# A change to a kernel

A Trainium2 kernel in Tile for eight cores. Each change is traced through the code before it is run; then its result is given, and at the end why.

## The inputs

From the reference program:

~~~python
D_MODEL = 2048
BATCH = 1
SEQ = 256
DEPTH = 1
GRID_W = 64
CTX_LEN = 256
RET_HEADS = 8
RET_DK = 128
RET_DV = 128
RET_CHUNK = 128
RET_W = RET_HEADS * RET_DV
MLA_HEADS = 8
MLA_Q_LORA = 512
MLA_KV_LORA = 256
MLA_NOPE = 128
MLA_ROPE = 64
MLA_DV = 128
MLA_W = MLA_HEADS * MLA_DV
Q_BLOCK = 128
MIX_W = RET_W + MLA_W
IN_SIZES = (RET_HEADS * RET_DK, RET_HEADS * RET_DK, RET_W, RET_W, MLA_Q_LORA, MLA_KV_LORA, MLA_ROPE)
IN_W = sum(IN_SIZES)
N_GROUPS = 4
EXPERTS_PER_GROUP = 8
TOP_K = 2
D_EXPERT = 512
ROPE_BASE = 10000.0
EPS = 1e-6
DEEPNORM_ALPHA = (2.0 * DEPTH) ** 0.25
DEEPNORM_BETA = (8.0 * DEPTH) ** -0.25
F32 = jnp.float32
kernel_name = 'hybrid_retention_mla_hmoe_diffusion_block'
~~~

The reference program's inputs, by name, type and shape, before any split over the cores:

~~~text
x: bfloat16 [1, 256, 2048]
c: bfloat16 [1, 2048]
ctx: bfloat16 [1, 256, 2048]
c_ctx: bfloat16 [2048]
w_ada: bfloat16 [1, 2048, 12288]
b_ada: bfloat16 [1, 12288]
w_in: bfloat16 [1, 2048, 4928]
ret_decay: bfloat16 [1, 2, 8]
ret_gn_w: bfloat16 [1, 1024]
mla_q_norm: bfloat16 [1, 512]
mla_kv_norm: bfloat16 [1, 256]
w_uq: bfloat16 [1, 512, 1536]
w_ukv: bfloat16 [1, 256, 2048]
w_o: bfloat16 [1, 2048, 2048]
ln1_w: bfloat16 [1, 2048]
ln1_b: bfloat16 [1, 2048]
router_group_w: bfloat16 [1, 2048, 4]
router_group_b: bfloat16 [1, 4]
router_expert_w: bfloat16 [1, 4, 2048, 8]
router_expert_b: bfloat16 [1, 4, 8]
expert_w_gate: bfloat16 [1, 4, 8, 2048, 512]
expert_w_up: bfloat16 [1, 4, 8, 2048, 512]
expert_w_down: bfloat16 [1, 4, 8, 512, 2048]
ln2_w: bfloat16 [1, 2048]
ln2_b: bfloat16 [1, 2048]
~~~

## The kernel

This version passes the check below. Parts that the changes do not touch are left out, as marked.

~~~python
import numpy as np
from concourse import mybir
from contextlib import ExitStack
import concourse.bass as bass
from concourse.kernels.custom_comms.mesh import (
    tile_mesh_allgather_device as allgather, tile_mesh_alltoall_device as alltoall)
from concourse.replica_groups import get_cc_xor_peer_info
G = [list(range(8))]
ALL = ("core_a", "core_b", "hbm")
BF, F16, F32 = mybir.dt.bfloat16, mybir.dt.float16, mybir.dt.float32
AF = mybir.ActivationFunctionType
OP = mybir.AluOpType
EPS = 1e-6
ALPHA = 2.0 ** 0.25
D = 2048
C = 64
RING = 20
RING2 = 9
FETCH = (10, 1, 8, 2, 48)
def input_shard_spec():
    return {
        "w_uq": (None, None, ALL), "w_ukv": (None, None, ALL),
        "ret_decay": (None, None, ALL), "ret_gn_w": (None, ALL),
    }
def rope_tables():
    pos = np.arange(256)
    rows, cols = pos // 64, pos % 64
    def table(width):
        half = width // 2
        fr = 10000.0 ** (-np.arange(0, half, 2, dtype=np.float32) / half)
        cs, sn = [], []
        for p in (rows, cols):
            a = p[:, None].astype(np.float32) * fr[None].astype(np.float32)
            cs += [np.cos(a)]
            sn += [np.sin(a)]
        return np.concatenate(cs, 1), np.concatenate(sn, 1)
    c1, s1 = table(128)
    c2, s2 = table(64)
    t = np.concatenate([c1, s1, c2, s2], 1).astype(np.float32)
    return np.ascontiguousarray(t.reshape(2, 128, 192).transpose(1, 0, 2)).astype(np.float16)
def kernel(tc, ins, outs):
    nc = tc.nc
    V, A, P, T, S = nc.vector, nc.scalar, nc.gpsimd, nc.tensor, nc.sync
# ... lines 44 to 58 left out
    with ExitStack() as top:
# ... lines 60 to 66 left out
        def ps(dt=F32):
            return psp.tile([128, 512 if dt == F32 else 1024], dt, name="ps", tag="ps")
        def warm(n):
            for _ in range(n):
                w_ = ps()
                T.matmul(out=w_[:], lhsT=id16, rhs=k16[:, 0:512], start=True, stop=True)
        bulk = []
        small = []
        def load(o, i, ahead=3, after=None):
            ins_ = S.dma_start(out=o, in_=i)
            if len(bulk) >= ahead:
                tc.add_manual_dep(ins_.ins, bulk[-ahead].ins.name, mybir.DependencyInfo(
                    mybir.DependencyClass.Sync, mybir.DependencyReason.DATA), reason="pace")
            if after is not None:
                tc.add_manual_dep(ins_.ins, after.ins.name, mybir.DependencyInfo(
                    mybir.DependencyClass.Sync, mybir.DependencyReason.DATA), reason="behind the exchange")
            bulk.append(ins_)
            if small:
                o, i = small.pop(0)
                S.dma_start(out=o, in_=i)
            return ins_
        def load_ada(pool, part, after=None):
            ts = []
            for hf in range(2):
                t = (pool.tile([128, 8, 256], BF, name="ada%d%d" % (part, hf), offset=4096 * (1 + 2 * part + hf)) if pool is pa
                     else wtile([128, 8, 256]))
                src = ins["w_ada"][0, :, bass.ds(pid * 256 + 2048 * part, 256)].rearrange("(p k) c -> p k c", p=128)
                load(t[:], src[:, 8 * hf:8 * hf + 8, :], after=None if hf else after)
                ts.append(t)
            return ts
        xc = pa.tile([64, 2048], BF, name="xc", offset=0)
        cc = sb.tile([128, 2, 16], BF, name="cc")
        k16 = sb.tile([128, 512], F16, name="k16")
        sel = sb.tile([32, 15, 128], F16, name="csel")
        ropec = p1.tile([128, 2, 192], F16, name="ropec")
        brow = sb.tile([6, 256], BF, name="brow")
# ... lines 103 to 111 left out
        wlx = pa.tile([128, 16, 104], BF, name="wlx", offset=45056)
        load(wlx[:], i=ins["w_in"][0, :, bass.ds(pid * 104 + 4096, 104)].rearrange("(k p) c -> p k c", p=128))
        wlc = pa.tile([128, 16, 40], BF, name="wlc", offset=48384)
        load(wlc[:], ins["w_in"][0, :, bass.ds(pid * 40 + 4608, 40)].rearrange("(k p) c -> p k c", p=128))
        wuq = p1.tile([128, 4, 192], BF, name="wuq")
        load(wuq[:], ins["w_uq"][0].rearrange("(p k) c -> p k c", p=128))
        wukv = p1.tile([128, 2, 256], BF, name="wukv")
# ... lines 119 to 122 left out
        mhalf = sb.tile([128, 8], F32, name="mhalf")
        P.memset(mhalf[:], -0.5)
        dec = p1.tile([128, 2], BF, name="dec")
        P.dma_start(out=dec[:], in_=ins["ret_decay"].rearrange("a b c -> a (b c)").broadcast_to([128, 2]))
        nrm = p1.tile([128, 6], BF, name="nrm")
        P.dma_start(out=nrm[:, 0:4], in_=ins["mla_q_norm"][0].rearrange("(p k) -> p k", p=128))
        P.dma_start(out=nrm[:, 4:6], in_=ins["mla_kv_norm"][0].rearrange("(p k) -> p k", p=128))
        P.dma_start(out=ropec[:], in_=c_rope[:, :, :])
        one16 = sb.tile([128, 128], F16, name="one16")
        P.memset(one16[:], 1.0)
        dmat = p1.tile([128, 512], F32, name="dmat")
# ... lines 134 to 142 left out
        P.tensor_copy(sel[0:8, 7:15], id16[0:8, 0:8].unsqueeze(2).broadcast_to([8, 8, 128]))
        def rstd(o, var_eps, n):
            P.tensor_tensor(out=o, in0=var_eps, in1=mhalf[:o.shape[0], 0:n], op=OP.pow)
        KS = 128.0 ** -0.5
        dd, dm = [], []
        dmm = p1.tile([128, 2, 512], F32, name="dmm", tag="dmm")
        for sgn in (0, 1):
            a_ = p1.tile([128, 512], F32, name="dd%d" % sgn, tag="pe%d" % sgn)
# ... lines 151 to 155 left out
        lg = p1.tile([128, 6], F32, name="lg")
        V.scalar_tensor_tensor(out=lg[:, 0:2], in0=dec[:], scalar=-1.0, in1=dec[:], op0=OP.mult, op1=OP.min)
        A.activation(out=lg[:, 2:4], in_=lg[:, 0:2], func=AF.Exp)
        A.activation(out=lg[:, 2:4], in_=lg[:, 2:4], func=AF.Ln, bias=1.0)
        sc = pa.tile([128, 2, 16], F32, name="sc", offset=26784)
        sth = pa.tile([128, 2, 16], F32, name="sth", offset=26912)
        sh = sb.tile([128, 16, 2, 2], F16, name="sh")
        A.activation(out=sth[:], in_=cc[:], func=AF.Tanh, scale=0.5)
        st6 = pa.tile([64, 4, 6], F32, name="st6", offset=26624)
        for j in range(4):
            V.bn_stats(out=st6[:, j, :], in_=xc[:, 512 * j:512 * j + 512])
        mv = pa.tile([64, 4], F32, name="mv", offset=26752)
        V.bn_aggr(out=mv[:, 0:2], in_=st6[:])
        V.tensor_scalar(out=mv[:, 1:2], in0=mv[:, 1:2], scalar1=EPS, scalar2=None, op0=OP.add)
        rstd(mv[:, 2:3], mv[:, 1:2], 1)
        xn = pa.tile([64, 2048], F16, name="xn", offset=20480)
        xto = pa.tile([128, 16, 64], F16, name="xto", offset=24576)
        pt = ps(F16)
        for hf in range(2):
            hs = slice(1024 * hf, 1024 * hf + 1024)
            V.tensor_scalar(out=xn[:, hs], in0=xc[:, hs], scalar1=mv[:, 0:1], scalar2=mv[:, 2:3],
                            op0=OP.subtract, op1=OP.mult)
            for k in range(8 * hf, 8 * hf + 8):
                T.transpose(out=pt[:, 64 * k:64 * k + 64], in_=xn[:, 128 * k:128 * k + 128], identity=id16[:64, :64])
            o_ = xto[:, 8 * hf:8 * hf + 8].rearrange("p k t -> p (k t)")
            if hf:
                pin = V.tensor_copy(o_, pt[:, 512:1024])
            else:
                A.copy(out=o_, in_=pt[:, 0:512])
        xtg = pa.tile([128, 8, 16, 64], F16, name="xtg", offset=28672)
        V.scalar_tensor_tensor(out=sc[:], in0=sth[:], scalar=1.0, in1=cc[:], op0=OP.add, op1=OP.mult)
        V.tensor_scalar(out=sc[:], in0=sc[:], scalar1=0.5, scalar2=None, op0=OP.mult)
        V.tensor_copy(sh[:, :, 0, :].rearrange("p k s -> p s k"), sc[:])
        V.tensor_tensor(out=sh[:, :, 1, :].rearrange("p k s -> p s k"), in0=sc[:],
                        in1=sh[:, :, 0, :].rearrange("p k s -> p s k"), op=OP.subtract)
        V.tensor_scalar(out=lg[:, 0:2], in0=dec[:], scalar1=0.0, scalar2=None, op0=OP.min)
        V.tensor_tensor(out=lg[:, 0:2], in0=lg[:, 0:2], in1=lg[:, 2:4], op=OP.subtract)
        nlg = p1.tile([128, 4], F32, name="nlg")
        V.tensor_scalar(out=nlg[:, 0:1], in0=lg[:, 1:2], scalar1=-1.0, scalar2=None, op0=OP.mult)
        V.tensor_scalar(out=nlg[:, 2:4], in0=lg[:, 0:2], scalar1=256.0, scalar2=None, op0=OP.mult)
        dk = p1.tile([128, 4, 256], F32, name="dk")
        dkc, dkx = dk[:, 0:2].rearrange("p a b -> p (a b)"), dk[:, 2:4].rearrange("p a b -> p (a b)")
        A.activation(out=dd[0][:], in_=dd[0][:], func=AF.Exp, scale=lg[:, 0:1])
        A.activation(out=dd[1][:], in_=dd[1][:], func=AF.Exp, scale=nlg[:, 0:1])
        dtmp = p1.tile([128, 512], F32, name="dtmp")
        A.activation(out=dkc, in_=dmat[:], func=AF.Exp, scale=lg[:, 0:1], bias=nlg[:, 2:3])
        A.activation(out=dtmp[:], in_=dmat[:], func=AF.Exp, scale=nlg[:, 0:1], bias=nlg[:, 3:4])
        id32 = sb.tile([128, 128], F32, name="id32")
        blk32 = sb.tile([128, 128], F32, name="blk32")
# ... lines 205 to 209 left out
        bcol = sb.tile([128, 6, 2], F32, name="bcol")
        V.tensor_copy(bcol[:].rearrange("p j h -> p h j"), pb_[:, 0:12].rearrange("p (h j) -> p h j", h=2))
        def ada_mm(dst, ts, h, n):
            for k in range(16):
                T.matmul(out=dst, lhsT=ts[k // 8][:, k % 8, 128 * h:128 * h + 128],
                         rhs=sh[:, k, :, 0:n], start=k == 0, stop=k == 15)
        mo = pa.tile([128, 2, 2, 2], F32, name="mo", offset=27040)
# ... lines 217 to 226 left out
        modg = pa.tile([128, 8, 2, 2, 2], F32, name="modg", offset=50944)
# ... lines 228 to 238 left out
        xa = sb.tile([128, 512], F32, name="xa")
        A.activation(out=xa[:], in_=px[:], func=AF.Copy, scale=ALPHA)
        win = pa.tile([128, 16, 512], BF, name="win", offset=53248)
        def load_win(hf, after):
            for j, c0 in enumerate((par * 1024 + pair * 256 + 1024, par * 3072 + pair * 256)):
                load(after=after, o=win[:, 8 * hf:8 * hf + 8, 256 * j:256 * j + 256],
                     i=ins["w_in"][0, 1024 * hf:1024 * hf + 1024, bass.ds(c0, 256)].rearrange("(k p) c -> p k c", p=128))
        load_win(0, mo_in)
        xm = pa.tile([128, 16, 2, 256], F16, name="xm", offset=69632)
        eng = "VAVVAVPVVAVVAVPVVAVVAVPVVAVVAVPV"
        for k in range(16):
            for s in range(2):
# ... lines 251 to 254 left out
                if e_ == "A":
                    A.activation(out=o_, in_=i_, func=AF.Identity, bias=shf, scale=scl)
                else:
                    (V if e_ == "V" else P).tensor_scalar(out=o_, in0=i_, scalar1=scl, scalar2=shf, op0=OP.mult, op1=OP.add)
        rope = p1.tile([128, 2, 384], F32, name="rope")
# ... lines 260 to 270 left out
        lat = pa.tile([128, 288], F16, name="lat", offset=49664)
# ... lines 272 to 280 left out
        lx = p1.tile([128, 2, 832], F16, name="lx", tag="lx")
        lc = p1.tile([128, 2, 320], F16, name="lc")
        cnk = p1.tile([128, 2048], F16, name="cnk", tag="t8a")
        cn = cnk[:, 0:1024].rearrange("p (a b) -> p a b", a=2)
        kn = cnk[:, 1024:2048].rearrange("p (a b) -> p a b", a=4)
        ckt = p1.tile([128, 2048], F16, name="ckt", tag="t8b")
        cnt = ckt[:, 0:1024].rearrange("p (a b) -> p a b", a=4)
        knt = ckt[:, 1024:2048].rearrange("p (a b) -> p a b", a=2)
        qp = p1.tile([128, 2, 64], F16, name="qp")
        kp = p1.tile([128, 2, 64], F16, name="kp")
# ... lines 291 to 297 left out
        def do_rope(dst, src, th, n, nh, c0, s0):
            w = 4 * nh
            ct = rope[:, th, c0:c0 + w].unsqueeze(1).broadcast_to([128, n, w])
            t1 = p1.tile([128, 256], F32, name="rp1")
            t2 = p1.tile([128, 256], F32, name="rp2")
# ... lines 303 to 311 left out
        nrmf = p1.tile([128, 6], F32, name="nrmf")
        A.copy(out=nrmf[:], in_=nrm[:])
        V.tensor_tensor(out=dkx, in0=dd[0][:], in1=dm[0], op=OP.mult)
        V.tensor_tensor(out=dd[1][:], in0=dd[1][:], in1=dm[1], op=OP.mult)
        V.tensor_tensor(out=dkx, in0=dkx, in1=dd[1][:], op=OP.add)
        V.tensor_tensor(out=dkc, in0=dkc, in1=dtmp[:], op=OP.add)
        V.tensor_scalar(out=dkc, in0=dkc, scalar1=KS, scalar2=None, op0=OP.mult)
        gnw = p1.tile([128, 128], BF, name="gnw")
        lrow = p1.tile([4, 4, 512], BF, name="lrow")
        rb = sb.tile([32, 36], BF, name="rb")
# ... lines 322 to 326 left out
        rwg = sb.tile([128, 4, 4, 4], BF, name="rwg")
        rwe = sb.tile([128, 4, 4, 4, 8], BF, name="rwe")
# ... lines 329 to 333 left out
        kvc = [ps(), ps()]
        def main_x(hf, th):
            for k in range(8 * hf, 8 * hf + 8):
                T.matmul(out=qkvg[th][:], lhsT=xm[:, k, 0, 128 * th:128 * th + 128], rhs=win[:, k, :],
                         start=k == 0, stop=k == 15)
        def main_c(hf, th):
            for k in range(8 * hf, 8 * hf + 8):
                T.matmul(out=kvc[th][:, 0:256], lhsT=xm[:, k, 1, 128 * th:128 * th + 128],
                         rhs=win[:, k, 0:256], start=k == 0, stop=k == 15)
# ... lines 343 to 348 left out
        def do_rope(dst, src, ct, st, n, w):
            t1 = p1.tile([128, 256], F32, name="rp1")
            t2 = p1.tile([128, 256], F32, name="rp2")
            t1v = t1[:, 0:n * w].rearrange("p (n w) -> p n w", n=n)
            t2v = t2[:, 0:n * w].rearrange("p (n w) -> p n w", n=n)
            V.tensor_tensor(out=t1v, in0=src, in1=ct, op=OP.mult)
            f = w // 4
            for a in range(2):
                v = [x.rearrange("p n (h a f) -> p n h a f", h=2, a=2) for x in (t2v, src, st)]
                for i in range(n) if n * 2 > 4 else [slice(0, n)]:
                    V.tensor_tensor(out=v[0][:, i, :, a, :], in0=v[1][:, i, :, 1 - a, :], in1=v[2][:, i, :, a, :], op=OP.mult)
            V.tensor_tensor(out=dst, in0=t1v, in1=t2v, op=OP.add)
        ss = p1.tile([128, 6], F32, name="ss")
        junk = p1.tile([128, 512], F32, name="junk", tag="pe1")
        junk2 = p1.tile([128, 512], F32, name="junk2", tag="pe0")
# ... lines 364 to 368 left out
        for i in (4, 5, 2, 3):
            s_, n = srcs[i]
            A.activation(out=junk[:, 0:n], in_=s_, func=AF.Square, accum_out=ss[:, i:i + 1])
        V.tensor_scalar(out=ss[:, 0:2], in0=ss[:, 0:2], scalar1=1.0 / 512, scalar2=EPS, op0=OP.mult, op1=OP.add)
        rs = p1.tile([128, 6], F32, name="rs")
        rstd(rs[:, 0:2], ss[:, 0:2], 2)
        do_rope(kp[:], lx[:, :, 768:832], rope[:, :, 256:320], rope[:, :, 320:384], 2, 64)
        V.tensor_scalar(out=ss[:, 2:6], in0=ss[:, 2:6], scalar1=1.0 / 256, scalar2=EPS, op0=OP.mult, op1=OP.add)
        rstd(rs[:, 2:6], ss[:, 2:6], 4)
        for i in (0, 1, 4, 5, 2, 3):
            s_, n = srcs[i]
            if i in (0, 1, 4):
                V.tensor_scalar(out=cn[:, i] if i < 2 else kn[:, i - 2], in0=s_, scalar1=rs[:, i:i + 1], scalar2=None, op0=OP.mult)
            else:
                A.activation(out=kn[:, i - 2], in_=s_, func=AF.Copy, scale=rs[:, i:i + 1])
        pha.close()
        ring = phr.enter_context(tc.sbuf_pool(name="ring", bufs=1, reuse_waits="tile"))
# ... lines 386 to 388 left out
        def wtile(shape):
            o = order[slot[0]]
            pool, o = (ring, o) if o < RING else (rings[0], o - RING)
            t = pool.tile(shape, BF, name="ew%d" % slot[0], offset=4096 * o)
            slot[0] += 1
            return t
        rings = []
        ada25 = [load_ada(ring, j, lat_in if j == 2 else None) for j in (2, 3, 4)]
        wo = p1.tile([128, 2, 2048], BF, name="wo")
# ... lines 398 to 428 left out
        def fetch(n, after=None):
            i = len(bulk)
            for _, _ in zip(range(n), stream):
                pass
            if after is not None:
                tc.add_manual_dep(bulk[i].ins, after.ins.name, mybir.DependencyInfo(
                    mybir.DependencyClass.Sync, mybir.DependencyReason.DATA), reason="behind the exchange")
        fetch(FETCH[0])
        def mod_cols(j, ts):
            p_ = ps()
            for h in range(2):
                ada_mm(p_[:, 2 * h:2 * h + 2].unsqueeze(2), ts, h, 1)
            c_ = sb.tile([128, 2], F32, name="mc%d" % j)
            pv_ = p_[:, 0:4].rearrange("p (h l) -> p h l", h=2)
            V.tensor_tensor(out=c_[:], in0=pv_[:, :, 0], in1=bcol[:, j], op=OP.add)
            if j == 4:
                V.scalar_tensor_tensor(out=c_[:], in0=c_[:], scalar=1.0, in1=pv_[:, :, 1], op0=OP.add, op1=OP.add)
            else:
                V.tensor_tensor(out=c_[:], in0=c_[:], in1=pv_[:, :, 1], op=OP.add)
            return c_
        mrg = p1.tile([8, 4, 256], F32, name="mrg")
        def mod_rows(cols, name):
            n = len(cols)
            mrow = p1.tile([1, 1024], F32, name=name, tag="t8a")
            for i2 in range(0, n, 2):
                p_ = ps()
                for i in range(i2, min(n, i2 + 2)):
                    for h in range(2):
                        o0 = 256 * (i - i2) + 128 * h
                        T.transpose(out=p_[0:1, o0:o0 + 128], in_=cols[i][:, h:h + 1], identity=id32[:])
                w_ = 256 * min(2, n - i2)
                A.copy(out=mrow[:, 256 * i2:256 * i2 + w_], in_=p_[0:1, 0:w_])
            return mrow
        def spread(row, name):
            hl = p1.tile([8, 2, 256], F16, name="hl" + name)
            P.tensor_copy(hl[:, 0], row)
            P.tensor_tensor(out=hl[:, 1], in0=row, in1=hl[:, 0], op=OP.subtract)
            p_ = ps()
            for b in range(2):
                for l in range(2):
                    T.matmul(out=p_[:, 256 * b:256 * b + 256], lhsT=sel[0:8, 5 + b], rhs=hl[:, l], start=l == 0, stop=l == 1)
            t = sb.tile([128, 512], F32, name=name)
            A.copy(out=t[:], in_=p_[:])
            return t[:]
        def spread_ln(i):
            pw_ = ps()
            T.matmul(out=pw_[:], lhsT=sel[0:4, 4], rhs=lrow[:, i], start=True, stop=True)
            t = sb.tile([128, 512], BF, name="lnw%d" % i)
            A.copy(out=t[:], in_=pw_[:])
            lnw.append(t)
        lnw = []
        def transposed(i):
            pc = ps(F16)
            if i == 0:
# ... lines 483 to 486 left out
                for k in range(4):
                    if k % 2:
                        A.activation(out=cnt[:, k], in_=pc[:, 256 * k:256 * k + 256], func=AF.Copy, scale=nrmf[:, k:k + 1])
                    else:
                        V.tensor_scalar(out=cnt[:, k], in0=pc[:, 256 * k:256 * k + 256], scalar1=nrmf[:, k:k + 1],
                                        scalar2=None, op0=OP.mult)
            else:
                for k in range(2):
                    for t4 in (2, 3, 0, 1):
                        T.transpose(out=pc[:, 512 * k + 128 * t4:512 * k + 128 * t4 + 128],
                                    in_=kn[:, t4].rearrange("p (f k) -> p k f", k=2)[:, k], identity=id16)
                A.activation(out=knt[:, 0], in_=pc[:, 0:512], func=AF.Copy, scale=nrmf[:, 4:5])
                V.tensor_scalar(out=knt[:, 1], in0=pc[:, 512:1024], scalar1=nrmf[:, 5:6], scalar2=None, op0=OP.mult)
        ev = p1.tile([128, 2, 2, 3, 128], F16, name="ev", tag="dmm")
        ex = p1.tile([128, 2, 2, 3, 128], F16, name="ex")
# ... lines 502 to 520 left out
        kpt = p1.tile([64, 512], F16, name="kpt")
# ... lines 522 to 524 left out
        A.copy(out=kpt[:], in_=ppk[:64, 0:512])
# ... lines 526 to 531 left out
        qn = p1.tile([128, 256], F16, name="qn")
# ... lines 533 to 536 left out
        kno = p1.tile([128, 512], F16, name="kno")
# ... lines 538 to 540 left out
        A.copy(out=kno[:], in_=pkn[:])
        ppe = ps(F16)
        qpt = p1.tile([64, 256], F16, name="qpt")
# ... lines 544 to 546 left out
        qk = p1.tile([128, 2, 2, 128], F16, name="qk")
        sg = p1.tile([128, 2, 128], F32, name="sg")
        tg = p1.tile([128, 2, 128], F32, name="tg")
        def rope_main(th):
            A.activation(out=tg[:, th], in_=ex[:, 1, th, 1], func=AF.Tanh, scale=0.5)
            do_rope(qk[:, th], ex[:, 0, th, 0:2],
                    rope[:, th, 0:128].unsqueeze(1).broadcast_to([128, 2, 128]),
                    rope[:, th, 128:256].unsqueeze(1).broadcast_to([128, 2, 128]), 2, 128)
        pp = p1.tile([128, 2, 512], F16, name="pp")
        SCL = 192.0 ** -0.5
        psc = [ps(), ps()]
        mxs, pes = [], []
        def scores(th):
            T.matmul(out=psc[th][:], lhsT=qn[:, 128 * th:128 * th + 128], rhs=kno[:], start=True, stop=False)
            T.matmul(out=psc[th][:], lhsT=qpt[:, 128 * th:128 * th + 128], rhs=kpt[:], start=False, stop=True)
            mx = p1.tile([128, 8], F32, name="mx", tag="mx%d" % th)
            V.tensor_reduce(out=mx[:, 0:1], in_=psc[th][:], axis=mybir.AxisListType.X, op=OP.max)
            V.tensor_scalar(out=mx[:, 1:2], in0=mx[:, 0:1], scalar1=-SCL, scalar2=None, op0=OP.mult)
            pe_ = p1.tile([128, 512], F32, name="pe_", tag="pe%d" % th)
            A.activation(out=pe_[:], in_=psc[th][:], func=AF.Exp, scale=SCL, bias=mx[:, 1:2], accum_out=mx[:, 2:3])
            mxs.append(mx)
            pes.append(pe_)
# ... lines 569 to 575 left out
        for th in range(2):
            V.reciprocal(out=mxs[th][:, 3:4], in_=mxs[th][:, 2:3])
            V.tensor_scalar(out=pp[:, th], in0=pes[th][:], scalar1=mxs[th][:, 3:4], scalar2=None, op0=OP.mult)
        pq = ps(F16)
# ... lines 580 to 584 left out
        qkt = p1.tile([128, 768], F16, name="qkt")
        A.copy(out=qkt[:], in_=pq[:, 0:768])
        vm = p1.tile([128, 4, 128], F16, name="vm")
# ... lines 588 to 592 left out
        A.copy(out=vm[:].rearrange("p a b -> p (a b)"), in_=pv[:])
        ppt = ps(F16)
        pt_s = p1.tile([128, 4, 256], F16, name="pt_s")
# ... lines 596 to 599 left out
        at = p1.tile([128, 4, 256], F16, name="at")
# ... lines 601 to 607 left out
        A.copy(out=pt_s[:].rearrange("p a b -> p (a b)"), in_=ppt[:])
# ... lines 609 to 616 left out
        mixT = p1.tile([128, 2, 256], F16, name="mixT")
# ... lines 618 to 620 left out
        A.copy(out=mixT[:, 1], in_=pat[:, 0:256])
        ret = p1.tile([128, 2, 128], F16, name="ret")
        m2 = p1.tile([128, 2, 4], F32, name="m2")
        on = p1.tile([128, 2, 128], F32, name="on")
        for th in range(2):
            s6 = p1.tile([128, 6], F32, name="s6", tag="s6%d" % th)
            V.bn_stats(out=s6[:], in_=po[:, 128 * th:128 * th + 128])
            V.bn_aggr(out=m2[:, th, 0:2], in_=s6[:])
        V.tensor_scalar(out=m2[:, :, 2], in0=m2[:, :, 1], scalar1=EPS, scalar2=None, op0=OP.add)
        rstd(m2[:, :, 3], m2[:, :, 2], 2)
        for th in range(2):
            V.scalar_tensor_tensor(out=on[:, th], in0=po[:, 128 * th:128 * th + 128], scalar=m2[:, th, 0:1], in1=sg[:, th],
                                   op0=OP.subtract, op1=OP.mult)
        for th in range(2):
            V.tensor_scalar(out=ret[:, th], in0=on[:, th], scalar1=m2[:, th, 3:4], scalar2=None, op0=OP.mult)
        mcols += [mod_cols(4, ada25[2]), mod_cols(5, ada25[3])]
        pr = ps(F16)
        for th in range(2):
            T.transpose(out=pr[:, 128 * th:128 * th + 128], in_=ret[:, th], identity=id16)
        V.tensor_copy(mixT[:, 0], pr[:, 0:256])
        mrow = mod_rows(mcols, "mrow")
        part = p1.tile([128, 4, 2, 512], F16, name="part")
        recv = p1.tile([128, 4, 2, 512], F16, name="recv", tag="t8b")
        g2b = sb.tile([128, 4, 512], F16, name="g2b")
        g2h = sb.tile([8, 256], F16, name="g2h")
        def spread_gate2(q):
            pg2 = ps()
            for b in range(2):
                T.matmul(out=pg2[:, 256 * b:256 * b + 256], lhsT=sel[0:8, 7 + 2 * q + b], rhs=g2h[:], start=True, stop=True)
            A.copy(out=g2b[:, q], in_=pg2[:])
        with tc.collective(replica_groups=G, shared_outs=[mrg[:], recv[:]], sems=5, stream="wo") as cc_:
            i1 = cc_.remote_dma_broadcast_einops(mrg[:].rearrange("r j c -> r (j c)"), mrow[:],
                                                 remote_sem=cc_.sems[0], repeat="R p f -> S (R p) f")
            i2 = []
            for n in range(4):
                for th in range(2):
                    pw = ps()
                    for j in range(2):
                        T.matmul(out=pw[:], lhsT=mixT[:, j, 128 * th:128 * th + 128], rhs=wo[:, j, 512 * n:512 * n + 512],
                                 start=j == 0, stop=j == 1)
                    if th % 2:
                        pin = A.copy(out=part[:, n, th], in_=pw[:])
                    else:
                        V.tensor_copy(part[:, n, th], pw[:])
                i2.append(cc_.remote_dma_broadcast_einops(recv[:, n], part[:, n], remote_sem=cc_.sems[1 + n],
                                                          rearrange="R (S tl) th c -> S (R tl) th c", sizes={"tl": 16}))
                if n == 0:
                    fetch(FETCH[1], pin)
            cc_.wait_inc(cc_.sems[0], i1, acquire=[mrg[:]])
            gate1 = spread(mrg[:, 0], "gate1")
            spread_ln(0)
            for i in range(1, 4):
                spread_ln(i)
            mix = ps()
            for n in range(4):
                cc_.wait_inc(cc_.sems[1 + n], i2[n], acquire=[recv[:, n]])
                for th in range(2):
                    T.matmul(out=mix[32 * n:32 * n + 32, :], lhsT=sumk[:, 32 * th:32 * th + 32], rhs=recv[:, n, th],
                             start=th == 0, stop=th == 1, skip_group_check=True, tile_position=(0, 32 * n))
            shift2, scale2 = spread(mrg[:, 1], "shift2"), spread(mrg[:, 2], "scale2")
            P.tensor_copy(g2h[:], mrg[:, 3])
        phb.close()
        p2 = ph2.enter_context(tc.sbuf_pool(name="p2", bufs=1, side=right, reuse_waits="tile"))
        rings.append(ph2.enter_context(tc.sbuf_pool(name="ring2", bufs=1, side=right, reuse_waits="tile")))
        fetch(FETCH[2], pin)
        rr = p2.tile([128, 1088], F32, name="rr", tag="rr")
        rwf = rr[:, 0:576].rearrange("p (q j e) -> p q j e", q=4, j=4)
        ttT = rr[:, 576:1088].rearrange("p (j q) -> p j q", j=4)
        V.tensor_copy(rwf[:, :, :, 0:4], rwg[:])
        for g in range(4):
            V.tensor_copy(rwf[:, :, :, 4 + 8 * g:12 + 8 * g], rwe[:, g])
        ida = p2.tile([128, 128], F32, name="ida")
        V.tensor_scalar(out=ida[:], in0=id32[:], scalar1=ALPHA, scalar2=None, op0=OP.mult)
        epsc = p2.tile([128, 1], F32, name="epsc")
        P.memset(epsc[:], EPS)
        def norm_stats(u, pieces=1, before=None):
            s6 = p2.tile([128, 2, 6], F32, name="ls6", tag="ls6")
            m = p2.tile([128, 8], F32, name="lm", tag="lm")
            w = 512 // pieces
            for i in range(pieces):
                if before:
                    before(i)
                V.bn_stats(out=s6[:, i], in_=u(i) if before else u[:, w * i:w * i + w])
            V.bn_aggr(out=m[:, 0:2], in_=s6[:, 0:pieces])
            V.scalar_tensor_tensor(out=m[:, 1:2], in0=m[:, 0:1], scalar=m[:, 0:1], in1=m[:, 1:2], op0=OP.mult, op1=OP.add)
            pb = ps()
            T.matmul(out=pb[:, 0:2], lhsT=blk32[:], rhs=m[:, 0:2], start=True, stop=True)
            V.scalar_tensor_tensor(out=m[:, 5:6], in0=pb[:, 0:1], scalar=pb[:, 0:1], in1=epsc[:], op0=OP.mult, op1=OP.subtract)
            V.tensor_scalar(out=m[:, 2:3], in0=pb[:, 1:2], scalar1=m[:, 5:6], scalar2=None, op0=OP.subtract)
            rstd(m[:, 3:4], m[:, 2:3], 1)
            V.tensor_copy(m[:, 4:5], pb[:, 0:1])
            return m[:, 4:5], m[:, 3:4]
        def spread_all_gate2():
            for q in range(4):
                spread_gate2(q)
        def affine_norm(dst, u, w, b, between=None):
            mu, rs_ = norm_stats(u)
            if between:
                between()
            tmp = p2.tile([128, 512], F32, name="tmp", tag="tmp")
            V.scalar_tensor_tensor(out=tmp[:], in0=u, scalar=mu, in1=w, op0=OP.subtract, op1=OP.mult)
            V.scalar_tensor_tensor(out=dst, in0=tmp[:], scalar=rs_, in1=b, op0=OP.mult, op1=OP.add)
        u = p2.tile([128, 512], F32, name="u", tag="u")
        uh = p2.tile([128, 2, 512], F32, name="uh", tag="uh")
        h = uh[:, 1]
        V.tensor_tensor(out=u[:], in0=mix[:], in1=gate1, op=OP.mult)
        V.tensor_tensor(out=u[:], in0=u[:], in1=xa[:], op=OP.add)
        affine_norm(h[:], u[:], lnw[0][:], lnw[1][:], spread_all_gate2)
        t32 = uh[:, 0]
        t16 = p2.tile([128, 512], F16, name="t16", tag="t16")
        affine_norm(t32[:], h[:], scale2, shift2)
        warm(4)
        t16i = V.tensor_copy(t16[:], t32[:])
        fetch(FETCH[3], t16i)
        tg_ = p2.tile([128, 4, 2, 512], F16, name="tgath", tag="q8a")
        allgather(tc, tg_[:].rearrange("p q h c -> p (q h) c"), t16[:], "R (a tl) c -> S (R tl) a c",
                  sizes={"tl": 16}, replica_groups=G, stream="tg")
        ptt = ps()
        for j in range(4):
            T.transpose(out=ptt[:, 128 * j:128 * j + 128], in_=t32[:].rearrange("p (f j) -> p j f", j=4)[:, j], identity=id32[:])
        warm(1)
        A.copy(out=rr[:, 576:1088], in_=ptt[:])
        plg = ps()
        for q in range(4):
            for j in range(4):
                T.matmul(out=plg[:32, 0:36], lhsT=ttT[:, j, 32 * q:32 * q + 32],
                         rhs=rwf[:, q, j, :], start=q == 0 and j == 0, stop=q == 3 and j == 3)
        acc = [psp.tile([128, 256], F32, name="acc%d" % b, tag="acc%d" % b, bufs=1) for b in range(2)]
        for b in range(2):
            T.matmul(out=acc[b][:], lhsT=ida[:], rhs=h[:, 256 * b:256 * b + 256], start=True, stop=False, skip_group_check=True)
        warm(12)
        lgt = p2.tile([32, 36], F32, name="lgt")
        V.tensor_tensor(out=lgt[:], in0=plg[:32, 0:36], in1=rb[:], op=OP.add)
        rt = p2.tile([32, 16], F32, name="rt")
        oh = p2.tile([32, 2, 4], F32, name="oh")
        em = p2.tile([32, 4, 8], F32, name="em")
        ex = p2.tile([32, 32], F32, name="ex")
        s2 = p2.tile([32, 32], F32, name="s2")
        gt = p2.tile([32, 32], F32, name="gt")
        emf = em[:].rearrange("p g e -> p (g e)")
        X = mybir.AxisListType.X
        V.tensor_reduce(out=rt[:, 0:1], in_=lgt[:, 0:4], axis=X, op=OP.max, negate=True)
        V.tensor_scalar(out=oh[:, 0], in0=lgt[:, 0:4], scalar1=rt[:, 0:1], scalar2=0.0, op0=OP.add, op1=OP.is_equal)
        A.activation(out=rt[:, 4:8], in_=lgt[:, 0:4], func=AF.Exp, bias=rt[:, 0:1], accum_out=rt[:, 1:2])
        V.tensor_scalar(out=oh[:, 1], in0=oh[:, 0], scalar1=-1.0, scalar2=1e30, op0=OP.add, op1=OP.mult)
        V.tensor_tensor(out=em[:], in0=lgt[:, 4:36].rearrange("p (g e) -> p g e", g=4),
                        in1=oh[:, 0].unsqueeze(2).broadcast_to([32, 4, 8]), op=OP.mult)
        V.tensor_tensor(out=em[:], in0=em[:], in1=oh[:, 1].unsqueeze(2).broadcast_to([32, 4, 8]), op=OP.add)
        V.max(out=rt[:, 8:16], in_=emf)
        V.tensor_scalar(out=ex[:], in0=emf, scalar1=rt[:, 8:9], scalar2=None, op0=OP.subtract)
        A.activation(out=ex[:], in_=ex[:], func=AF.Exp)
        V.tensor_scalar(out=s2[:], in0=emf, scalar1=rt[:, 9:10], scalar2=None, op0=OP.is_ge)
        V.scalar_tensor_tensor(out=s2[:], in0=ex[:], scalar=1.0, in1=s2[:], op0=OP.mult, op1=OP.mult, accum_out=rt[:, 2:3])
        V.tensor_tensor(out=rt[:, 2:3], in0=rt[:, 2:3], in1=rt[:, 1:2], op=OP.mult)
        V.reciprocal(out=rt[:, 3:4], in_=rt[:, 2:3])
        gti = V.tensor_scalar(out=gt[:], in0=s2[:], scalar1=rt[:, 3:4], scalar2=None, op0=OP.mult)
        fetch(FETCH[4], gti)
        gx = p2.tile([128, 2, 4], F32, name="gx")
        alltoall(tc, gx[:], gt[:], "R (th tl) (S e) -> S (R tl) th e", sizes={"th": 2, "e": 4}, replica_groups=G, stream="gx")
        gxa = p2.tile([128, 2, 32], F32, name="gxa")
        allgather(tc, gxa[:], gt[:], "R (th tl) e -> S (R tl) th e", sizes={"th": 2}, replica_groups=G, stream="gxa")
        mk = p2.tile([128, 8], F16, name="mk")
        gxv = gx[:].rearrange("p a b -> p (a b)")
        V.tensor_scalar(out=mk[:], in0=gxv, scalar1=0.0, scalar2=None, op0=OP.is_gt)
        ppos = ps()
        T.matmul(out=ppos[:, 0:8], lhsT=tri16, rhs=mk[:], start=True, stop=False, skip_group_check=True)
        T.matmul(out=ppos[:, 4:8], lhsT=one16[:], rhs=mk[:, 0:4], start=False, stop=True, skip_group_check=True)
        pos = p2.tile([128, 8], F32, name="pos")
        V.tensor_scalar(out=pos[:], in0=mk[:], scalar1=-1024.0, scalar2=1024.0, op0=OP.mult, op1=OP.add)
        V.tensor_tensor(out=pos[:], in0=pos[:], in1=ppos[:, 0:8], op=OP.add)
        selt = p2.tile([128, 8, 64], F16, name="sel")
        selg = p2.tile([128, 8, 64], F16, name="selg")
        V.tensor_tensor(out=selt[:], in0=iota16.unsqueeze(1).broadcast_to([128, 8, 64]),
                        in1=pos[:].unsqueeze(2).broadcast_to([128, 8, 64]), op=OP.is_equal)
        V.tensor_tensor(out=selg[:], in0=selt[:], in1=gxv.unsqueeze(2).broadcast_to([128, 8, 64]), op=OP.mult)
        tsel = p2.tile([128, 16, 256], F16, name="tsel", tag="q8b")
        tgv = tg_[:]
        def gather(k2):
            pg = ps()
            for k in range(2):
                for th in range(2):
                    T.matmul(out=pg[:, 256 * k:256 * k + 256], lhsT=tgv[:, k2 // 2, th, 128 * ((2 * k2 + k) % 4):128 * ((2 * k2 + k) % 4) + 128],
                             rhs=selt[:, 4 * th:4 * th + 4].rearrange("p a b -> p (a b)"), start=th == 0, stop=th == 1)
            o_ = tsel[:, 2 * k2:2 * k2 + 2].rearrange("p a b -> p (a b)")
            if k2 % 2:
                A.copy(out=o_, in_=pg[:])
            else:
                V.tensor_copy(o_, pg[:])
        sgt = p2.tile([128, 2, 2, 128], F16, name="sgt")
        def gates_out():
            psg = ps(F16)
            for pr_ in range(2):
                for th in range(2):
                    T.transpose(out=psg[:, 256 * pr_ + 128 * th:256 * pr_ + 128 * th + 128],
                                in_=selg[:, 4 * th + 2 * pr_:4 * th + 2 * pr_ + 2].rearrange("p a b -> p (a b)"), identity=id16)
            V.tensor_copy(sgt[:].rearrange("p a b c -> p (a b c)"), psg[:, 0:512])
        yss = {}
        ypart = p2.tile([128, 2, 4, 512], F16, name="ypart", tag="q8d")
        recv2 = p2.tile([128, 4, 2, 512], F16, name="recv2", tag="q8b")
        ypre = p2.tile([128, 4, 2, 512], F16, name="ypre")
        def down(pr_, n, c0=0, w=512):
            if pr_ not in yss:
                yss[pr_] = p2.tile([128, 2048], F16, name="ysel", tag="ysel")
            py = ps()
            for ft in range(4):
                for i in range(2):
                    e = 2 * pr_ + i
                    rhs = (chunks[e, 2, n][:, ft, c0:c0 + w] if pr_ else chunks[e, 2, ft][:, 512 * n:512 * n + 512])
                    T.matmul(out=py[64 * i:64 * i + 64, 0:w], lhsT=hids[pr_][:, ft, 64 * i:64 * i + 64], rhs=rhs,
                             start=ft == 0, stop=ft == 3, skip_group_check=True)
            V.tensor_tensor(out=yss[pr_][:, 512 * n + c0:512 * n + c0 + w], in0=py[:, 0:w], in1=g2b[:, n, c0:c0 + w], op=OP.mult)
        hids = {}
        banks, ths = {}, {}
        def grow(pr_, gu, ks):
            if (pr_, gu) not in banks:
                banks[pr_, gu] = ps()
            for k in ks:
                for i in range(2):
                    e = 2 * pr_ + i
                    T.matmul(out=banks[pr_, gu][64 * i:64 * i + 64, :], lhsT=tsel[:, k, 64 * e:64 * e + 64],
                             rhs=chunks[e, gu, k // 4][:, k % 4, :], start=k == 0, stop=k == 15, skip_group_check=True)
        def silu(pr_):
            th_ = p2.tile([128, 512], F32, name="th_", tag="th_")
            A.activation(out=th_[:], in_=banks[pr_, 0][:], func=AF.Tanh, scale=0.5)
            V.scalar_tensor_tensor(out=th_[:], in0=th_[:], scalar=1.0, in1=banks[pr_, 0][:], op0=OP.add, op1=OP.mult)
            ths[pr_] = th_
        def hidden(pr_, between=None):
            hid = p2.tile([128, 512], F16, name="hid", tag="hid")
            hidT = p2.tile([128, 4, 128], F16, name="hidT", tag="hidT%d" % pr_)
            for c in (0, 256):
                V.scalar_tensor_tensor(out=hid[:, c:c + 256], in0=ths[pr_][:, c:c + 256], scalar=0.5,
                                       in1=banks[pr_, 1][:, c:c + 256], op0=OP.mult, op1=OP.mult)
            if between:
                between()
            ph_ = ps(F16)
            for f in (0, 2):
                for ft in (f, f + 1):
                    T.transpose(out=ph_[:, 128 * ft:128 * ft + 128], in_=hid[:, 128 * ft:128 * ft + 128], identity=id16)
                V.tensor_copy(hidT[:, f:f + 2].rearrange("p a b -> p (a b)"), ph_[:, 128 * f:128 * f + 256])
            hids[pr_] = hidT
# ... lines 861 to 869 left out
        mka = p2.tile([128, 64], F16, name="mka")
        gxav = gxa[:].rearrange("p a b -> p (a b)")
        V.tensor_scalar(out=mka[:], in0=gxav, scalar1=0.0, scalar2=None, op0=OP.is_gt)
# ... lines 873 to 875 left out
        full = p2.tile([1, 40], F32, name="full")
        fulli = p2.tile([1, 8], mybir.dt.int32, name="fulli")
        V.scalar_tensor_tensor(out=full[:, 0:32], in0=pcn[0:1, 0:32], scalar=32.0, in1=iota16[0:1, 0:32], op0=OP.mult, op1=OP.add)
        V.max(out=full[:, 32:40], in_=full[:, 0:32])
        V.tensor_copy(fulli[:], full[:, 32:40])
        ET = mybir.EngineType
        LIM = 32 * C + 31
        def score(i, engines=(ET.PE, ET.DVE, ET.Activation, ET.Pool)):
            return nc.values_load(fulli[:, i:i + 1], engines=list(engines), min_val=0, max_val=8223,
                                  skip_runtime_bounds_check_because="32 times a count of at most 256 tokens and an index")
        wx = [p2.tile([128, 2048], BF, name="wx"), p2.tile([128, 2048], BF, name="wx1", tag="uh")]
        pidp = P.partition_id()
        def spare_weights(s_):
            return (wx[2 * (s_ % 2)][:, 0:2048].rearrange("p (w k f) -> p w k f", w=2, k=16), wx[1][0:64])
        def fetchx(s_, e):
            wgu, wd = spare_weights(s_)
            for gu in range(2):
                P.dma_start(out=wgu[:, gu], in_=experts[gu][bass.ds(e, 1), :, bass.ds(pidp * 64, 64)].rearrange(
                    "o (k p) f -> p (o k) f", p=128))
            P.dma_start(out=wd, in_=experts[2][bass.ds(e, 1), bass.ds(pidp * 64, 64), :].rearrange("o p c -> p (o c)"))
# ... lines 896 to 900 left out
            for th in range(2):
                py = ps()
                T.matmul(out=py[:], lhsT=sgt[:, 0, th], rhs=yss[0][:, 512 * n:512 * n + 512], start=True, stop=True)
                if th:
                    V.tensor_copy(ypre[:, n, th], py[:])
                else:
                    A.copy(out=ypre[:, n, th], in_=py[:])
        grow(1, 0, range(8, 16))
        silu(1)
        flag = score(0)
        with tc.If(flag > LIM):
            wx += [p2.tile([128, 2176], BF, name="wx3", tag="rr")]
            wds = p2.tile([128, 2048], F16, name="wds", tag="ysel")[0:64]
            tT = p2.tile([128, 16, 256], F16, name="tT", tag="q8d")
            fx = p2.tile([128, 512], F32, name="fx", tag="tmp")
            hx = p2.tile([128, 512], F16, name="hx", tag="t16")
            thx, gva = fx[0:64, 0:256], fx[:, 256:320]
            hidx, gvb = hx[0:64, 0:256], hx[:, 256:384].rearrange("p (t f) -> p t f", t=2)
            def prepare():
                pq = ps()
                T.matmul(out=pq[:, 0:64], lhsT=tri16, rhs=mka[:], start=True, stop=False, skip_group_check=True)
                T.matmul(out=pq[:, 32:64], lhsT=one16[:], rhs=mka[:, 0:32], start=False, stop=True, skip_group_check=True)
                V.tensor_scalar(out=gva, in0=pq[:, 0:64], scalar1=float(C), scalar2=None, op0=OP.is_ge)
                V.tensor_tensor(out=gva, in0=gva, in1=gxav, op=OP.mult)
                for q in range(4):
                    pg = ps(F16)
                    for k in range(4):
                        for th in range(2):
                            T.transpose(out=pg[:, 256 * k + 128 * th:256 * k + 128 * th + 128],
                                        in_=tgv[:, q, th, 128 * k:128 * k + 128], identity=id16)
                    A.copy(out=tT[:, 4 * q:4 * q + 4].rearrange("p k t -> p (k t)"), in_=pg[:])
            def spare(s_, e):
                wgu, wd = spare_weights(s_)
                for th in range(2):
                    V.tensor_copy(gvb[:, th], gva[:, bass.ds(e + 32 * th, 1)].broadcast_to([128, 64]))
                for n in range(4):
                    V.tensor_tensor(out=wds[:, 512 * n:512 * n + 512], in0=wd[:, 512 * n:512 * n + 512], in1=g2b[0:64, n], op=OP.mult)
                pgx = [ps(), ps(), ps()]
                for th in range(2):
                    T.matmul(out=pgx[2][0:64, 128 * th:128 * th + 128], lhsT=gvb[:, th], rhs=id16, start=True, stop=True)
                for gu in range(2):
                    for k in range(16):
                        T.matmul(out=pgx[gu][0:64, 0:256], lhsT=wgu[:, gu, k], rhs=tT[:, k], start=k == 0, stop=k == 15)
                A.activation(out=thx, in_=pgx[0][0:64, 0:256], func=AF.Tanh, scale=0.5)
                V.scalar_tensor_tensor(out=thx, in0=thx, scalar=1.0, in1=pgx[0][0:64, 0:256], op0=OP.add, op1=OP.mult)
                V.scalar_tensor_tensor(out=thx, in0=thx, scalar=0.5, in1=pgx[1][0:64, 0:256], op0=OP.mult, op1=OP.mult)
                V.tensor_tensor(out=hidx, in0=thx, in1=pgx[2][0:64, 0:256], op=OP.mult)
                for n in range(4):
                    for th in range(2):
                        py = ps()
                        T.matmul(out=py[:], lhsT=id16, rhs=ypre[:, n, th], start=True, stop=False)
                        T.matmul(out=py[:], lhsT=hidx[:, 128 * th:128 * th + 128], rhs=wds[:, 512 * n:512 * n + 512],
                                 start=False, stop=True)
                        (V.tensor_copy if th else A.copy)(out=ypre[:, n, th], in_=py[:])
            def too_full(s_, sc_):
                e = sc_ % 32
                if s_:
                    fetchx(s_, e)
                else:
                    prepare()
                spare(s_, e)
                if s_ < 6:
                    nxt = score(s_ + 1)
                    with tc.If(nxt > LIM):
                        too_full(s_ + 1, nxt)
            too_full(0, flag)
        grow(1, 1, range(16))
        last = {}
        pieces = ((0, 0, 512), (1, 0, 512), (2, 0, 512), (3, 0, 256), (3, 256, 256))
        def open_bank(i):
            n, c0, w = pieces[i]
            for th in range(2):
                last[i, th] = ps()
                T.matmul(out=last[i, th][:, 0:w], lhsT=id16, rhs=ypre[:, n, th, c0:c0 + w], start=True, stop=False,
                         skip_group_check=True)
        hidden(1, lambda: open_bank(3))
        ob = p2.tile([128, 512], BF, name="ob")
        og = p2.tile([128, 4, 2, 512], BF, name="og", tag="q8a")
        ogv = og[:].rearrange("p q h c -> p (q h) c")
        with tc.collective(replica_groups=G, shared_outs=[recv2[:]], sems=5, stream="y") as cc_:
            incs = []
            def spread_tokens(i):
                n, c0, w = pieces[i]
                ys = []
                for th in range(2):
                    py = (last[i, th] if n > 1 else ps())[:, 0:w]
                    T.matmul(out=py, lhsT=sgt[:, 1, th], rhs=yss[1][:, 512 * n + c0:512 * n + c0 + w],
                             start=n < 2, stop=True, skip_group_check=n > 1)
                    if n < 2:
                        yt = p2.tile([128, 512], F16, name="yt", tag="yt%d" % th)
                        A.copy(out=yt[:], in_=py)
                        py = yt[:]
                    ys.append(py)
                return ys
            def send(i, ys):
                n, c0, w = pieces[i]
                cs = slice(c0, c0 + w)
                for th in range(2):
                    if n > 1:
                        (V.tensor_copy if th and n == 3 else A.copy)(out=ypart[:, th, n, cs], in_=ys[th])
                    else:
                        V.tensor_tensor(out=ypart[:, th, n, cs], in0=ys[th], in1=ypre[:, n, th, cs], op=OP.add)
                incs.append(cc_.remote_dma_broadcast_einops(recv2[:, n, :, cs], ypart[:, :, n, cs], remote_sem=cc_.sems[i],
                                                            rearrange="R (S tl) th c -> S (R tl) th c", sizes={"tl": 16}))
            def ysum(i):
                n, c0, w = pieces[i]
                cs = slice(c0, c0 + w)
                cc_.wait_inc(cc_.sems[i], incs[i], acquire=[recv2[:, n, :, cs]])
                for th in range(2):
                    for b in range(c0 // 256, (c0 + w) // 256):
                        T.matmul(out=acc[b][32 * n:32 * n + 32, :], lhsT=sumk[:, 32 * th:32 * th + 32],
                                 rhs=recv2[:, n, th, 256 * b:256 * b + 256], start=False, stop=th == 1, skip_group_check=True,
                                 tile_position=(0, 32 * n))
            down(1, *pieces[0])
            down(1, *pieces[1])
            send(0, spread_tokens(0))
            down(1, *pieces[2])
            send(1, spread_tokens(1))
            open_bank(2)
            ys = spread_tokens(2)
            down(1, *pieces[3])
            send(2, ys)
            down(1, *pieces[4])
            open_bank(4)
            for i in (3, 4):
                send(i, spread_tokens(i))
            for i in range(3):
                ysum(i)
            mu, rs_ = norm_stats(lambda i: acc[i][:], 2, lambda i: ysum(3 + i))
        tmp = p2.tile([128, 512], F32, name="tmp", tag="tmp")
        with tc.collective(replica_groups=G, shared_outs=[og[:]], sems=2, stream="og") as cc_:
            incs = []
            for hf in range(2):
                cs = slice(256 * hf, 256 * hf + 256)
                V.scalar_tensor_tensor(out=tmp[:, cs], in0=acc[hf][:], scalar=mu, in1=lnw[2][:, cs], op0=OP.subtract, op1=OP.mult)
            for hf in range(2):
                cs = slice(256 * hf, 256 * hf + 256)
                V.scalar_tensor_tensor(out=ob[:, cs], in0=tmp[:, cs], scalar=rs_, in1=lnw[3][:, cs], op0=OP.mult, op1=OP.add)
                incs.append(cc_.remote_dma_broadcast_einops(ogv[:, :, cs], ob[:, cs], remote_sem=cc_.sems[hf],
                                                            repeat="R (a tl) c -> S (R tl) a c", sizes={"tl": 16}))
            for hf in range(2):
                cs = slice(256 * hf, 256 * hf + 256)
                cc_.wait_inc(cc_.sems[hf], incs[hf], acquire=[og[:, :, :, cs]])
                for th in range(2):
                    (S if th else A).dma_start(
                        out=out[0, 128 * th:128 * th + 128, :].rearrange("p (q c) -> p q c", q=4)[:, :, cs],
                        in_=og[:, :, th, cs])
        for st in (ph2, phr):
            st.close()
~~~

## The check

Each version is built for the chip and then run in the instruction-level simulator with its race detector on. The run must end, and the outputs must be finite and agree with the reference within bounds. A version can fail by a data race, a semaphore race, a deadlock, NaN or inf, wrong values, a read of memory that it has not written, or a refusal by the build. The simulator fills memory that was never written with NaN and refuses most reads of bytes that still belong to an earlier tile. Tile gives a tile its slot at its first write; tiles of one tag take their slots in the order in which the code first writes them, while other ready work may be reordered; a deadlock over slots is found when the kernel is built. The race detector takes semaphore waits and drains, with what follows from them, as order. Queue order serves between TensorE's matmuls and transposes, except in the row-tile case below; on another engine it does not order a compute instruction's write after an earlier compute instruction's read, whatever the distance. It also counts as data races, when nothing orders them, two engines on one PSUM bank and 32-partition quadrant, reads included; two matmuls from different row tiles of one tiling mode into one bank and quadrant; and two Pool instructions in which different Q7 cores both read or both write the same 16 partitions, the cores being counted from each operand's start partition. A wait on an engine's compute instruction covers its earlier compute instructions. Most reads of SBUF or PSUM bytes last written under another tensor's name are refused, padding included.

## Change 1, to the kernel above

~~~diff
--- before.py
+++ after.py
@@ -706,8 +706,7 @@
             pb = ps()
             T.matmul(out=pb[:, 0:2], lhsT=blk32[:], rhs=m[:, 0:2], start=True, stop=True)
             V.scalar_tensor_tensor(out=m[:, 5:6], in0=pb[:, 0:1], scalar=pb[:, 0:1], in1=epsc[:], op0=OP.mult, op1=OP.subtract)
-            V.tensor_scalar(out=m[:, 2:3], in0=pb[:, 1:2], scalar1=m[:, 5:6], scalar2=None, op0=OP.subtract)
-            rstd(m[:, 3:4], m[:, 2:3], 1)
+            P.scalar_tensor_tensor(out=m[:, 3:4], in0=pb[:, 1:2], scalar=m[:, 5:6], in1=mhalf[:, 0:1], op0=OP.subtract, op1=OP.pow)
             V.tensor_copy(m[:, 4:5], pb[:, 0:1])
             return m[:, 4:5], m[:, 3:4]
         def spread_all_gate2():
@@ -1033,8 +1032,6 @@
             for hf in range(2):
                 cs = slice(256 * hf, 256 * hf + 256)
                 V.scalar_tensor_tensor(out=tmp[:, cs], in0=acc[hf][:], scalar=mu, in1=lnw[2][:, cs], op0=OP.subtract, op1=OP.mult)
-            for hf in range(2):
-                cs = slice(256 * hf, 256 * hf + 256)
                 V.scalar_tensor_tensor(out=ob[:, cs], in0=tmp[:, cs], scalar=rs_, in1=lnw[3][:, cs], op0=OP.mult, op1=OP.add)
                 incs.append(cc_.remote_dma_broadcast_einops(ogv[:, :, cs], ob[:, cs], remote_sem=cc_.sems[hf],
                                                             repeat="R (a tl) c -> S (R tl) a c", sizes={"tl": 16}))
~~~

### Trace

1. The diff, hunk by hunk.
- Hunk 1, in `norm_stats`: two Vector instructions, `V.tensor_scalar(out=m[:, 2:3], in0=pb[:, 1:2], ...)` and `rstd(m[:, 3:4], m[:, 2:3], 1)` (a Pool `tensor_tensor` with `OP.pow`), become one `P.scalar_tensor_tensor` that writes `m[:, 3:4]`. Its operands are `pb[:, 1:2]`, `m[:, 5:6]` and `mhalf[:, 0:1]`. Column 2 of `m` is no longer written.
- Hunk 2, in the last collective (`stream="og"`): two loops over `hf` are fused. For each half the order is now tmp, ob, send. It touches `tmp`, `ob`, `acc[0]`, `acc[1]`, `ogv`, `cc_.sems[0]` and `cc_.sems[1]`.

2. Hunk 1, the memory of each operand. `pb = ps()`, and `ps` returns `psp.tile([128, 512 if dt == F32 else 1024], dt, name="ps", tag="ps")`. The creation of `psp` is in a part left out. Is `pb` in PSUM? The line `T.matmul(out=pb[:, 0:2], lhsT=blk32[:], rhs=m[:, 0:2], start=True, stop=True)` writes it, and the Trainium skill page "PSUM — Partial Sum Buffer" says TensorE's only output path is PSUM. So `pb` is a PSUM tile, whatever the hidden line spells.

3. Hunk 1, the engine. The line `V, A, P, T, S = nc.vector, nc.scalar, nc.gpsimd, nc.tensor, nc.sync` makes `P` the GpSimd engine. The new instruction therefore has `in0=pb[:, 1:2]`, a PSUM operand, on GpSimd. May that engine read PSUM in any form? The same skill page says GpSimd can neither read nor write PSUM, and that the back end's verifier fails a GpSimd op with a PSUM operand. `P` is named explicitly, so no engine picker can move the instruction. The question stays open in no direction: the operand is illegal.

4. Do the passing lines already give Pool a PSUM operand somewhere? `P.tensor_copy(hl[:, 0], row)` reads `mrg`, an SBUF tile of `p1`. `P.tensor_copy(g2h[:], mrg[:, 3])` also reads `mrg`. `P.tensor_copy(sel[0:8, 7:15], id16[0:8, 0:8]...)` reads a constant that serves as a TensorE identity, hence SBUF. The old `rstd` read `m[:, 2:3]`, which Vector had first moved from `pb` into SBUF. The removed `V.tensor_scalar` was exactly that move from PSUM.

5. Hunk 1, values, had the operand been legal. First call: `m[:, 5:6]` is mean² − EPS, written by the Vector line before. The new form gives (E[x²] − (mean² − EPS)) ^ (−0.5), with `mhalf` set by `P.memset(mhalf[:], -0.5)`. Shapes are [128, 1] for `in0`, `in1`, the scalar and the output. This equals the old result. Nobody reads `m[:, 2:3]`: the return is `m[:, 4:5], m[:, 3:4]`. The arithmetic closes.

6. Hunk 1, order. `m[:, 5:6]` is written by Vector and read by Pool; that dependency is over a tile and receives its semaphore automatically. The next Vector line, `V.tensor_copy(m[:, 4:5], pb[:, 0:1])`, reads the same bank of `pb` as the Pool instruction. Same-bank accesses of two engines within one tensor are serialized by Tile, so no race would arise there.

7. Hunk 1, number of calls. `norm_stats` is traced for `affine_norm(h[:], ...)`, for `affine_norm(t32[:], ...)` and for the final `norm_stats(lambda i: acc[i][:], 2, ...)`. Each trace emits the Pool instruction unconditionally, outside any `tc.If`. The first already occurs well before the router.

8. Hunk 2, first trip, hf=0. cs = 0:256. Vector writes `tmp[:, 0:256]` from `acc[0]`, then `ob[:, 0:256]` from it, and the send carries `ob[:, 0:256]` on `sems[0]`. Last trip, hf=1: cs = 256:512, `acc[1]`, `sems[1]`. Is anything of half 1 read before its writing? `ob[:, cs]` reads only `tmp[:, cs]` of its own trip, written by the line directly above. `rs_` and `mu` come from before the collective. The Vector pair is now adjacent, write then read of `tmp`; the dependency tracked on the tile supplies the wait.

9. Hunk 2, semaphores and lists. `incs` receives index 0, then index 1, as before; the wait loop uses `cc_.wait_inc(cc_.sems[hf], incs[hf], acquire=[og[:, :, :, cs]])`. Each semaphore has one send and one wait. The column ranges are disjoint, so the send of half 0 does not touch `ob[:, 256:512]` while Vector writes it. This hunk closes clean.

10. Space: no tile is added and none grows.

11. Weighing. Hunk 2 only reorders independent halves. Hunk 1 is right in values and order but gives GpSimd a PSUM input, `in0=pb[:, 1:2]`, in every call and on every schedule. That fault belongs to the building of the kernel, before any simulated access. The forecast is a refusal by the build over the Pool instruction's PSUM operand.

Verdict before the run: the build refuses it (chance of passing: 2 in 100).

### Result

The version was refused by the build.

~~~text
ValueError: I-1256: Engine Pool is invalid for TensorScalarPtr instruction. Must be DVE. A scalar_tensor_tensor runs only on the Vector engine (DVE), and the compiler refuses the program. Use nc.vector.scalar_tensor_tensor
~~~

## Trying a fix

Message I-1256 says that a scalar_tensor_tensor, named TensorScalarPtr there, runs only on DVE and was given to Pool. The only such printed line is the change's `P.scalar_tensor_tensor` in `norm_stats`. The build names the form, not the PSUM operand of step 3, yet `in0=pb[:, 1:2]` is a second slip in that line: the Trainium skill page "PSUM — Partial Sum Buffer" bars GpSimd from PSUM. A repair that stays on Pool needs a Pool form and SBUF inputs. Moving the line to Vector would rest on `OP.pow` there, while every printed pow is a Pool `tensor_tensor`. So one Vector copy brings both columns of `pb` to `m[:, 6:8]`, and Pool subtracts and then calls `rstd`. The subtraction stays off Vector and the fused loops stay.

~~~diff
--- before.py
+++ after.py
@@ -707,7 +707,8 @@
             T.matmul(out=pb[:, 0:2], lhsT=blk32[:], rhs=m[:, 0:2], start=True, stop=True)
             V.scalar_tensor_tensor(out=m[:, 5:6], in0=pb[:, 0:1], scalar=pb[:, 0:1], in1=epsc[:], op0=OP.mult, op1=OP.subtract)
-            P.scalar_tensor_tensor(out=m[:, 3:4], in0=pb[:, 1:2], scalar=m[:, 5:6], in1=mhalf[:, 0:1], op0=OP.subtract, op1=OP.pow)
-            V.tensor_copy(m[:, 4:5], pb[:, 0:1])
-            return m[:, 4:5], m[:, 3:4]
+            V.tensor_copy(m[:, 6:8], pb[:, 0:2])
+            P.tensor_tensor(out=m[:, 2:3], in0=m[:, 7:8], in1=m[:, 5:6], op=OP.subtract)
+            rstd(m[:, 3:4], m[:, 2:3], 1)
+            return m[:, 6:7], m[:, 3:4]
         def spread_all_gate2():
             for q in range(4):
~~~

Both Pool instructions are `tensor_tensor` on SBUF columns, with subtract and pow, which passing lines already use. Columns 6 and 7 lie inside the eight of `m` and were unused, so space is unchanged. Tile orders the copy, subtraction and pow through `m`, and all operands start at partition 0, so the cores keep their own partitions. The values stay E[x²] − (mean² − EPS). The fused output loops keep disjoint halves and one semaphore each; a hidden fault there seems unlikely. Chance of passing: 93 in 100.

The patched version passed the check.

The pass confirms that the patch cures the fault: Pool gets only `tensor_tensor` on SBUF columns. It was not run on a chip. The one-instruction fusion is given up. Pool's subtraction and the fused loops passed together. One phrase is false, "every printed pow is a Pool `tensor_tensor`": the refused `P.scalar_tensor_tensor` has `op1=OP.pow` too. Pow on Vector was not tried.

## Why change 1 failed

The rule comes from the message: the Vector engine alone has scalar_tensor_tensor. Before the change, `V.tensor_scalar(...)` did the subtraction and `rstd` the power with a Pool `tensor_tensor`, two forms that their engines have. The same pair kept Pool off PSUM, since Vector put the difference in `m[:, 2:3]` first.

The PSUM operand `in0=pb[:, 1:2]` is a second fault of the same line. No message reports it, and whether it would have been refused alone was not run.

On a chip. The build refuses this version, so no program exists and nothing reaches a chip.

The trace in hindsight. The outcome was reached by a cause other than the reported one, on the right line. Steps 2 and 3 decided it: the PSUM operand on `P`. That is a real fault by the skill page, but the build stopped at the instruction's engine.

Step 11 is false in "a refusal by the build over the Pool instruction's PSUM operand": the message gives the instruction form and its engine as the reason. Step 1 is false in calling the replaced pair "two Vector instructions": `rstd` issues a Pool `tensor_tensor`, as its own parenthesis says, so only the subtraction moved from Vector to Pool. Step 5 tested shapes and values "had the operand been legal", and no step asked whether Pool has this instruction.

The PSUM fault is absent from the patched version, where Vector copies `pb[:, 0:2]` into `m[:, 6:8]` and Pool reads only `m` and `mhalf`. The result therefore does not settle it, nor the ordering in step 6, since Vector is now the only reader of `pb`. The second hunk's loop fusion stays in the patched version, which supports steps 8 and 9. Step 2 inferred the PSUM pool from the matmul, soundly.

To carry over. When a fusion moves work to another engine, check first that the engine has that instruction at all (here scalar_tensor_tensor is Vector-only), then whether it can reach each operand's memory; GpSimd cannot reach PSUM.
